# A change to a kernel

A Trainium2 kernel in Tile. Each change is traced through the code before it is run; then its result is given, and at the end why.

## The inputs

From the reference program:

~~~python
D_MODEL = 1024
BATCH = 1
SEQ = 256
DEPTH = 2
CTX_LEN = 256
GRID_W = 64
S5_W = D_MODEL // 4
S5_GC = 16
S5_G = S5_W // S5_GC
S5_P = 64
MLA_H = D_MODEL // 128
MLA_NOPE = 64
MLA_ROPE = 32
MLA_V = 64
MLA_QR = D_MODEL // 4
MLA_KVR = D_MODEL // 8
MLA_W = MLA_H * MLA_V
MLA_SCALE = (MLA_NOPE + MLA_ROPE) ** -0.5
ROPE_AXIS = MLA_ROPE // 2
ROPE_BASE = 10000.0
Q_BLOCK = 128
ML_H = D_MODEL // 256
ML_D = 64
ML_W = ML_H * ML_D
ML_CHUNK = 64
ML_CONV = 3
MIX_W = S5_W + MLA_W + ML_W
IN_SIZES = (S5_W, MLA_QR, MLA_KVR, MLA_ROPE, ML_W, ML_W, ML_W, ML_W, 4 * ML_H)
N_IN = sum(IN_SIZES)
N_EXPERTS = 64
TOP_K = 8
N_EXPERT_GROUPS = 8
TOP_GROUPS = 4
EPG = N_EXPERTS // N_EXPERT_GROUPS
EXPERT_F = D_MODEL // 4
SHARED_F = D_MODEL // 4
ROUTED_SCALE = 2.5
ROUTE_BLOCK = 128
DEEPNORM_ALPHA = (2 * DEPTH) ** 0.25
DEEPNORM_BETA = (8 * DEPTH) ** -0.25
LN_EPS = 1e-5
kernel_name = 'hybrid_s5_mla_mlstm_moe_diffusion_trunk'
_first_inputs = setup_inputs
~~~

The reference program's inputs, by name, type and shape:

~~~text
x: float32 [1, 256, 1024]
c: float32 [1, 1024]
ctx: float32 [1, 256, 1024]
c_ctx: float32 [1024]
ada_w: float32 [2, 1024, 6144]
ada_b: float32 [2, 6144]
w_in: float32 [2, 1024, 1712]
s5_lambda_re: float32 [2, 2, 16, 64]
s5_lambda_im: float32 [2, 2, 16, 64]
s5_log_step: float32 [2, 2, 16]
s5_b_re: float32 [2, 2, 16, 64, 16]
s5_b_im: float32 [2, 2, 16, 64, 16]
s5_c_re: float32 [2, 2, 16, 16, 64]
s5_c_im: float32 [2, 2, 16, 16, 64]
s5_d: float32 [2, 256]
s5_glu_w: float32 [2, 256, 256]
s5_glu_b: float32 [2, 256]
mla_q_norm: float32 [2, 256]
mla_w_q_up: float32 [2, 256, 768]
mla_kv_norm: float32 [2, 128]
mla_w_kv_up: float32 [2, 128, 1024]
ml_conv_w: float32 [2, 3, 512]
ml_conv_b: float32 [2, 512]
ml_gate_b: float32 [2, 4, 4]
ml_norm_g: float32 [2, 256]
w_out: float32 [2, 1024, 1024]
ln1_g: float32 [2, 1024]
ln1_b: float32 [2, 1024]
ln2_g: float32 [2, 1024]
ln2_b: float32 [2, 1024]
router_w: float32 [2, 1024, 64]
router_bias: float32 [2, 64]
exp_w_gate: float32 [2, 64, 1024, 256]
exp_w_up: float32 [2, 64, 1024, 256]
exp_w_down: float32 [2, 64, 256, 1024]
sh_w_gate: float32 [2, 1024, 256]
sh_w_up: float32 [2, 1024, 256]
sh_w_down: float32 [2, 256, 1024]
~~~

## The kernel

This version passes the check below. Parts that the changes do not touch are left out, as marked.

~~~python
import math
from contextlib import ExitStack
import numpy as np
import concourse.bass as bass
import concourse.tile as tile
from concourse import mybir
from concourse.bass import ds
F32 = mybir.dt.float32
BF16 = mybir.dt.bfloat16
I32 = mybir.dt.int32
AF = mybir.ActivationFunctionType
OP = mybir.AluOpType
# ... lines 13 to 16 left out
D = 1024
DEPTH = 2
NT = 512
TOK = (512, 256)
# ... lines 21 to 36 left out
def _constants():
    p = np.arange(128)
    parts = {}
    parts["ident"] = np.eye(128)
# ... lines 41 to 50 left out
    cs, sn = np.zeros((32, 256)), np.zeros((32, 256))
    for dd in range(32):
        ang = (row if dd < 16 else col) * inv[dd % 8]
        cs[dd] = np.cos(ang.astype(np.float64))
        sn[dd] = np.sin(ang.astype(np.float64)) * (-1 if (dd % 16) < 8 else 1)
    parts["cos"] = np.tile(cs, (4, 1))
# ... lines 57 to 71 left out
        live = np.zeros((128, len(u["tiles"])))
        for k, t in enumerate(u["tiles"]):
# ... lines 74 to 78 left out
    off, cols, at = {}, [], 0
    for k, v in parts.items():
        v = np.asarray(v, np.float32)
        off[k] = (at, v.shape[1])
        cols.append(v)
        at += v.shape[1]
    return np.ascontiguousarray(np.concatenate(cols, 1)), off
def prep(inp):
# ... lines 87 to 89 left out
    o["x"] = f["x"].reshape(256, D)
    o["ctx"] = f["ctx"].reshape(256, D)
    cc = np.stack([f["c"].reshape(D), f["c_ctx"]], 1)
# ... lines 93 to 98 left out
    sw = np.concatenate([np.arange(8, 16), np.arange(0, 8), np.arange(24, 32), np.arange(16, 24)])
    w = np.concatenate([u, mv, qc, kvc, mq, mk, kr, kr[:, :, sw], g, mo], 2)
    rows = lambda a, n: a.reshape(L, -1, n, 128, a.shape[2]).transpose(0, 1, 3, 2, 4).reshape(L, -1, 128, n * a.shape[2])
# ... lines 102 to 118 left out
    wq = np.concatenate([nope, rope.reshape(L, 256, 256), rope[..., sw].reshape(L, 256, 256)], 2)
# ... lines 120 to 138 left out
    def pack(wg, wu, wd):
        lead = wg.shape[:-2]
# ... lines 141 to 150 left out
    live = [list(x) if isinstance(x, tuple) else [x, 1] for x in streams]
# ... lines 152 to 166 left out
class Carve:
    def __init__(self, at):
        self.at, self.n, self.got = at, 0, {}
    def tile(self, shape, dt, name):
        if name not in self.got:
            n = math.prod(shape[1:])
            self.got[name] = self.at[:, self.n:self.n + n]
            self.n += n
            assert self.n <= self.at.shape[1]
        a = self.got[name]
        if len(shape) == 4:
            a = a.rearrange("p (a b c) -> p a b c", a=shape[1], b=shape[2])
        return a if dt == F32 else a.bitcast(dt)
def zipper(*gens):
    live = list(gens)
    while live:
        for g in list(live):
            if next(g, g) is g:
# ... lines 185 to 187 left out
def plan(l):
# ... lines 189 to 194 left out
    for q, kind in ((8, "X"), (7, "A"), (6, "B"), (5, "C"), (4, "L")):
        for r in left[q]:
            if q == 4:
                unit(kind, [r], [[(r, 0, 0, 128, caps[r])]])
                continue
            full, rest = (r, 0, 0, 128, 128), caps[r] - 128
            if q == 8:
                unit(kind, [r], [[full], [(r, 128, 0, 128, rest)]])
                continue
# ... lines 204 to 210 left out
    for r in left[3]:
        o = left[1].pop(0)
        unit("D", [r, o], [[(r, 0, 0, 96, caps[r]), (o, 0, 96, 32, caps[o])]])
# ... lines 214 to 227 left out
class Trunk:
    def __init__(self, ctx, tc, d, dbg=None):
# ... lines 230 to 236 left out
        self.cst = self.cp.tile([128, CST.shape[1]], F32, name="cst")
# ... lines 238 to 243 left out
        self.modd = [self.dram.tile([4, 2, D], F32, name=f"modd{l}") for l in range(DEPTH)]
        self.modc = [self.cp.tile([128, 16, 2], F32, name=f"modc{l}") for l in range(DEPTH)]
        self.x1 = [self.dram.tile([NT, D], F32, name=f"x1d{l}") for l in range(DEPTH)]
        self.x2 = self.dram.tile([NT, D], F32, name="x2d")
        self.fd = self.dram.tile([TOK[0], D], F32, name="fd")
        self.Y = [[self.dram.tile([TOK[l], D], F32, name=f"Y{l}{j}") for j in range(2)] for l in range(DEPTH)]
# ... lines 250 to 259 left out
    def c(self, name, rows=slice(0, 128)):
        a, n = COFF[name]
        return self.cst[rows, a:a + n]
    def bank(self, name="mm"):
        return self.psum.tile([128, 512], F32, name=name, tag="mm")
    def tpose(self, out, in_):
        self.nc.tensor.transpose(out, in_, self.c("ident")[:in_.shape[0], :in_.shape[0]])
# ... lines 267 to 280 left out
    def clear_y(self, l):
        for y in self.Y[l]:
# ... lines 283 to 301 left out
        ps = self.bank("ada")
# ... lines 303 to 332 left out
    def mod_row(self, pool, l, part, m, name):
        t = pool.tile([128, D], F32, name=name)
# ... lines 335 to 349 left out
    def ln_sums(self, pool, x, sums, spare, name):
        nc = self.nc
        nm = pool.tile([128, 2], F32, name=name + "nm")
        nc.vector.tensor_scalar(out=nm[:, 1:2], in0=sums, scalar1=-D ** -1.5, scalar2=None, op0=OP.mult)
        nc.vector.tensor_scalar(out=nm[:, 0:1], in0=sums, scalar1=-1.0 / D, scalar2=None, op0=OP.mult)
        rs = pool.tile([128, 3], F32, name=name + "rs")
        nc.scalar.activation(spare, x, AF.Square, bias=nm[:, 1:2], scale=D ** -0.5, accum_out=rs[:, 2:3])
# ... lines 357 to 363 left out
    def ln_load(self, l, i):
        xt = self.lp.tile([128, D], F32, name="xt", bufs=4)
        self.nc.sync.dma_start(xt, self.x_src(l, i))
        return xt
    def ln_apply(self, i, xt, src=None):
        src = xt if src is None else src
        mv, rs, nb = self.ln_stats(self.lp, src, f"a{i}")
        self.nc.scalar.activation(xt, src, AF.Identity, bias=nb, scale=rs[:, 0:1])
    def ln_turn(self, xt):
        out = []
        for k4 in range(2):
            ps = self.bank("hT")
            for k in range(4):
                self.tpose(ps[:, k * 128:(k + 1) * 128], xt[:, (k4 * 4 + k) * 128:(k4 * 4 + k + 1) * 128])
# ... lines 378 to 389 left out
    def proj_T(self, w, hT, col, m, n0, base=0, name="pT"):
        ps = self.bank(name)
# ... lines 392 to 396 left out
    def proj_N(self, w, hT, col, n, i, name="pN"):
        ps = self.bank(name)
# ... lines 399 to 403 left out
    def exact_exp(self, out, x, pool, shape, name):
        v = self.nc.vector
        t = lambda n, dt=F32: pool.tile(shape, dt, name=name + n)
# ... lines 407 to 422 left out
        z, at, out = self.pz, 0, {}
# ... lines 424 to 428 left out
    def s5_base(self, l, tp):
# ... lines 430 to 448 left out
        k, r, sn, s2, cs = t("k"), t("r"), t("sn"), t("s2"), t("cs")
# ... lines 450 to 461 left out
        tt(cs, s2, s2, OP.mult)
        v.tensor_scalar(out=cs, in0=cs, scalar1=-2.0, scalar2=1.0, op0=OP.mult, op1=OP.add)
        nc.gpsimd.memset(PW[:, 0, :, 0], 1.0)
        nc.gpsimd.memset(PW[:, 1, :, 0], 0.0)
        tt(PW[:, 0, :, 1], er, cs, OP.mult)
# ... lines 467 to 484 left out
        are, aim = PW[:, 0, :, 1], PW[:, 1, :, 1]
# ... lines 486 to 505 left out
        cr, ci = cs, sn
# ... lines 507 to 529 left out
    def s5_tables(self, l, sp, tp, turns):
# ... lines 531 to 544 left out
        def products(q, MT):
            g = slice(4 * q, 4 * q + 4)
            for m in range(2):
                ps = self.bank("m1")
                for j in range(4):
                    self.tpose(ps[:, j * 128:(j + 1) * 128], MT[:, m, j, :])
# ... lines 551 to 553 left out
            for m in range(2):
                for j in range(4):
                    for dr in range(2):
                        rw = slice(64 * dr, 64 * dr + 64)
# ... lines 558 to 581 left out
        for q in range(4):
            g = slice(4 * q, 4 * q + 4)
# ... lines 584 to 588 left out
            X, Y = kX, kY
            tt(X, pr, cr, OP.mult)
            tt(Y, pi, ci, OP.mult)
            tt(KT[0][:, g], X, Y, OP.subtract)
            X, Y = kX, kY
            tt(X, pr, ci, OP.mult)
            tt(Y, pi, cr, OP.mult)
            v.scalar_tensor_tensor(out=KT[1][:, g], in0=X, scalar=-1.0, in1=Y, op0=OP.mult, op1=OP.subtract)
# ... lines 597 to 599 left out
            X, Y = mX, mY
            gt(X, rr, br, OP.mult)
            gt(Y, ri, bi, OP.mult)
            gt(v4(0), X, Y, OP.subtract)
            X, Y = mX, mY
            gt(X, rr, bi, OP.mult)
            gt(Y, ri, br, OP.mult)
            gt(v4(1), X, Y, OP.add)
# ... lines 608 to 634 left out
    def s5_main(self, l, tb, U, mp, cat, l_out):
# ... lines 636 to 641 left out
        def states(q):
            g = slice(4 * q, 4 * q + 4)
# ... lines 644 to 648 left out
            X = ps.rearrange("p (m g n) -> p m g n", m=2, g=4)
# ... lines 650 to 653 left out
            Y = mp.tile([128, 2, 4, 65], F32, name="Y", bufs=2)
            nc.gpsimd.memset(Y[:, :, :, 0], 0.0)
            w = lambda z: z.rearrange("p g (s n) -> p g s n", s=2)
            for m, op in enumerate((OP.add, OP.subtract)):
                tt(Y[0:64, m, :, 1:65], A[0:64, m], B[0:64, 1 - m], op)
                tt(w(Y[64:128, m, :, 1:65])[:, :, :, ::-1], w(A[64:128, m]), w(B[64:128, 1 - m]), op)
            E = mp.tile([128, 2, 4, 65], F32, name="E", bufs=2)
            for m in range(2):
                v.tensor_tensor_scan(out=E[:, m].rearrange("p g n -> p (g n)"), data0=dec[:, g].rearrange("p g n -> p (g n)"),
                                     data1=Y[:, m].rearrange("p g n -> p (g n)"), initial=0.0, op0=OP.mult, op1=OP.add)
# ... lines 664 to 692 left out
        for hh in range(2):
            ps = self.bank("yT")
            for t4 in range(4):
                self.tpose(ps[:, t4 * 128:(t4 + 1) * 128], y[:, hh * 4 + t4].rearrange("p a c -> p (a c)"))
            for par in range(2):
                nc.scalar.activation(gT[:, par, :, hh * 4:hh * 4 + 4].rearrange("p n t -> p t n"),
# ... lines 699 to 715 left out
    def rms(self, ps_list, gains, n, n0, pool, outs, extra, name):
        nc = self.nc
        ss = self.bank("ss")
        for b, ps in enumerate(ps_list):
# ... lines 720 to 725 left out
        for ps, g, o in zip(ps_list, gains, outs):
            nc.vector.scalar_tensor_tensor(out=o[:, n0:], in0=ps[:, n0:], scalar=g, in1=rs[:, n0:], op0=OP.mult, op1=OP.mult)
    def mla_inputs(self, l, zp, w, hT, last):
        nc = self.nc
        n0 = 256 if last else 0
# ... lines 731 to 734 left out
        ps = self.proj_T(w, hT, KVC, 128, 0)
        self.rms([ps], [col[:, 2:3]], 128, 0, self.zt, [kn], 0.0, "q")
        yield
        ps = []
# ... lines 739 to 743 left out
        ps = self.bank("kr")
        for i in range(4):
            nc.tensor.matmul(ps[64:128, i * 128:(i + 1) * 128], self.krn[:, i], self.c("ident"), start=True, stop=True)
        nc.scalar.copy(kr[64:96, 0:256], ps[64:96, 0:256])
        t1 = self.zt.tile([128, 256], F32, name="kr1")
        nc.vector.tensor_tensor(out=t1[64:96], in0=ps[64:96, 256:], in1=self.c("cos", slice(64, 96)), op=OP.mult)
        nc.vector.tensor_tensor(out=kr[64:96, 256:], in0=ps[96:128, 256:], in1=self.c("sin", slice(96, 128)), op=OP.mult)
        nc.vector.tensor_tensor(out=kr[64:96, 256:], in0=kr[64:96, 256:], in1=t1[64:96], op=OP.add)
        yield
    def mla(self, l, qn, kn, kr, mp, cat, last):
        nc, d, v = self.nc, self.d, self.nc.vector
        n0 = 256 if last else 0
# ... lines 756 to 760 left out
        on = mp.tile([128, 4, 512], F32, name="on")
# ... lines 762 to 766 left out
        def queries(h4):
# ... lines 768 to 775 left out
            for j in range(4):
                h = 4 * h4 + j
                qh[h] = mp.tile([96, NT], F32, name=f"qh{j}")
                r = slice(32 * j, 32 * j + 32)
                v.tensor_tensor(out=qh[h][64:96, 256:], in0=t1[r], in1=t2[r], op=OP.add)
                if not last:
# ... lines 782 to 795 left out
        def scores(it):
# ... lines 797 to 801 left out
            both = self.bank("s") if nk == 2 else None
            for t in range(2):
                qt = seg * 2 + t
                ps = both[:, t * n:(t + 1) * n] if both is not None else self.bank("s")
# ... lines 806 to 811 left out
        def turn(it):
            nk = it["nk"]
            it["pt"] = pt = mp.tile([128, 4, 2, 128], F32, name="pt", bufs=2)
            for t in range(2):
                pp = self.bank("pt")
                for kt in range(nk):
                    self.tpose(pp[:, kt * 128:(kt + 1) * 128], it["pr"][:, t, kt * 128:(kt + 1) * 128])
                (nc.scalar.copy if t else v.tensor_copy)(pt[:, 0:nk, t], pp[:, :nk * 128].rearrange("p (k q) -> p k q", k=nk))
        def outs(it):
            h, seg, nk = it["h"], it["seg"], it["nk"]
            po = self.bank("o")
            for kt in range(nk):
                for t in range(2):
                    nc.tensor.matmul(po[:, t * 64:(t + 1) * 64], it["pt"][:, kt, t], V[:, kt, h * 64:(h + 1) * 64],
                                     start=kt == 0 and t == 0, stop=kt == nk - 1 and t == 1)
            for t in range(2):
                o, a, sc = on[:, seg * 2 + t, h * 64:(h + 1) * 64], po[:, t * 64:(t + 1) * 64], it["sm"][:, t, 2:3]
# ... lines 829 to 838 left out
        items = [dict(h=h, seg=seg, nk=4 if seg else 2) for h in range(8) for seg in ((1,) if last else (1, 0))]
# ... lines 840 to 856 left out
        for qt in range(2 if last else 0, 4):
            ps = self.bank("oT")
            for b in range(4):
                self.tpose(ps[:, b * 128:(b + 1) * 128], on[:, qt, b * 128:(b + 1) * 128])
            (nc.scalar.copy if qt % 2 else v.tensor_copy)(cat[:, 0:4, qt * 128:(qt + 1) * 128], ps.rearrange("p (b n) -> p b n", b=4))
            yield
    def ml_conv(self, l, zp, w, hT, last):
# ... lines 864 to 866 left out
        for b in (2, 3, 0, 1):
            isq = b < 2
            n0 = 256 if (last and isq) else 0
# ... lines 870 to 875 left out
            sl = slice(n0 // 256, 2)
# ... lines 877 to 886 left out
    def gates(self, mp):
        nc, v = self.nc, self.nc.vector
        tt = lambda o, a, b, op: v.tensor_tensor(out=o, in0=a, in1=b, op=op)
        ps = self.bank("gT")
        for i in range(4):
            self.tpose(ps[:, i * 128:(i + 1) * 128], self.gpad[:, i].rearrange("p a b -> p (a b)"))
        G = mp.tile([128, NT], F32, name="G")
        nc.scalar.activation(G, ps, AF.Identity, bias=self.cols[:, 19:20])
# ... lines 895 to 906 left out
        def scan(out, data, pre, init, op0, op1):
            fw, bw = slice(0, 32), slice(32, 64)
            v.tensor_tensor_scan(out=out[fw], data0=pre[fw], data1=data[fw], initial=init, op0=op0, op1=op1)
            a, b = slice(0, 256), slice(256, 512)
# ... lines 911 to 922 left out
        ps = self.bank("amT")
        for c in range(4):
            self.tpose(ps[:, c * 128:(c + 1) * 128], AM[:, c * 128:(c + 1) * 128])
# ... lines 926 to 928 left out
        ps = self.bank("bmT")
        for c in range(4):
            self.tpose(ps[:, c * 64:(c + 1) * 64], bm[:, c * 128:(c + 1) * 128])
# ... lines 932 to 938 left out
        for r, o in ((slice(64, 96), 127), (slice(96, 128), 0)):
            tt(de[r], mv[r, :, o:o + 1].to_broadcast([32, 4, 8]), self.c("d8", r)[:, None, :].to_broadcast([32, 4, 8]), OP.mult)
        ps = self.bank("mo")
# ... lines 942 to 963 left out
    def mlstm(self, l, qT, kT, va, og, mp, cat, last):
# ... lines 965 to 968 left out
        for i in range(0, 4, 2):
            ps = self.bank("kkT")
            for c in range(2):
                for p2 in range(2):
                    self.tpose(ps[:, c * 256 + p2 * 128:c * 256 + p2 * 128 + 128], kT[p2][:, (i + c) * 128:(i + c + 1) * 128])
# ... lines 974 to 996 left out
        def weights(c):
            cs = slice(c * 128, (c + 1) * 128)
            st = [self.bank("sT") for _ in range(2)]
            for h in (0, 2, 1, 3):
                r = slice(64 * (h % 2), 64 * (h % 2) + 64)
                nc.tensor.matmul(st[h % 2][:, (h // 2) * 128:(h // 2) * 128 + 128], kT[h // 2][r, cs], qT[h // 2][r, cs], start=True, stop=True)
            for x in range(2):
                pm = self.bank("mb")
                for h in range(4):
                    row = 64 + 32 * x + h
                    lhs = self.c("ident", slice(64, 128))[:, row:row + 1].to_broadcast([64, 128])
                    nc.tensor.matmul(pm[:, h * 128:(h + 1) * 128], lhs, AM[64:128, cs], start=True, stop=True)
# ... lines 1009 to 1018 left out
        def outputs(c):
            hs[c] = mp.tile([128, 4, 64], F32, name="hs", bufs=3)
            for x in range(2):
# ... lines 1022 to 1027 left out
                if n:
# ... lines 1029 to 1031 left out
                    for k in range(2):
                        r = slice(64 * k, 64 * k + 64)
# ... lines 1034 to 1052 left out
        def norm(c):
# ... lines 1054 to 1070 left out
            for b in range(2):
                self.tpose(ps[:, b * 128:(b + 1) * 128], hf[:, b * 128:(b + 1) * 128])
            nc.scalar.copy(cat[:, 4:6, c * 128:(c + 1) * 128], ps[:, 0:256].rearrange("p (b n) -> p b n", b=2))
            yield
        chunks = range(2 if last else 0, 4)
# ... lines 1076 to 1081 left out
    def pool(self, es, name, bufs=1, **k):
        return es.enter_context(self.tc.tile_pool(name=name, bufs=bufs, **k))
# ... lines 1084 to 1096 left out
            self.hT = self.pool(self.hs, f"h{l}").tile([128, 8, NT], F32, name="hT")
# ... lines 1098 to 1107 left out
    def mixer(self, l):
        nc, d, tc = self.nc, self.d, self.tc
        last = l == DEPTH - 1
# ... lines 1111 to 1120 left out
        hT = self.hT
# ... lines 1122 to 1171 left out
        def gos():
            for i in range(4):
                n = 80 if last and i < 2 else 336
# ... lines 1175 to 1180 left out
        def rest():
            gens = dict(C=lambda: self.ml_conv(l, zp, w, hT, last), A=lambda: self.gates(self.gp), M=lambda: self.mla_inputs(l, zp, w, hT, last))
# ... lines 1183 to 1186 left out
            for grp in pace("rest", l, ("G", "CAM")):
                if pace("zip", l, 1):
# ... lines 1189 to 1199 left out
        def projections():
            with tc.tile_pool(name=f"s5u{l}", bufs=1) as up:
                yield from uvs(up)
            yield from rest()
        def states():
            yield from self.s5_tables(l, sp, tp, self.turns)
            ps_.close()
            yield from self.s5_main(l, self.tb, U, P(mps, "s5m", side="right"), cat5, last)
# ... lines 1208 to 1224 left out
        mla = self.mla(l, self.qn, self.kn, self.kr, mp1, cat2, last)
        ml = self.mlstm(l, self.qT, self.kT, va, og, mp2, cat2, last)
        x, y, z = pace("D", l, (2, 2, 1))
# ... lines 1228 to 1244 left out
    def post(self, l, cat, pp, mq, fT, sw):
        nc, d = self.nc, self.d
        v = nc.vector
        last = l == DEPTH - 1
        wo = self.wo
        tiles = (2, 3) if last else (0, 1, 2, 3)
        xts = {}
        def fetch(i):
            xts[i] = pp.tile([128, D], F32, name="pxt", bufs=2)
            nc.sync.dma_start(xts[i], self.x_src(l, i))
        g1, sh, sc = {}, {}, {}
        gn, bs = (pp.tile([128, D], F32, name=f"ln1{n}") for n in "gb")
        rw = pp.tile([128, 512], F32, name="rw")
        for m in (0,) if last else (1, 0):
            g1[m] = self.mod_row(pp, l, 2, m, f"g1{m}")
# ... lines 1260 to 1264 left out
            sc[m] = self.mod_row(pp, l, 4, m, f"sc2{m}")
            sh[m] = self.mod_row(pp, l, 3, m, f"sh2{m}")
            if len(g1) == 1:
                nc.sync.dma_start(rw, d["router_w"][l])
        nc.sync.dma_start(sw, d["sh_w"][l].rearrange("p (c f) -> p c f", c=6))
# ... lines 1270 to 1278 left out
        def norm(at):
# ... lines 1280 to 1282 left out
            t = pp.tile([128, D], F32, name="pt", bufs=2)
            for n in range(2):
                cs = slice(n * 512, (n + 1) * 512)
                v.tensor_tensor(out=t[:, cs], in0=st[at][n], in1=g1[m][:, cs], op=OP.mult)
            sums = pp.tile([128, 2], F32, name="sums", bufs=2)
            v.scalar_tensor_tensor(out=t, in0=xt, scalar=ALPHA, in1=t, op0=OP.mult, op1=OP.add, accum_out=sums[:, 0:1])
            x1 = pp.tile([128, D], F32, name="x1", bufs=2)
            self.ln_rows(x1, t, *self.ln_sums(pp, t, sums[:, 0:1], x1, "p"), gn, bs, accum_out=sums[:, 1:2])
            nc.sync.dma_start(self.x1[l][i * 128:(i + 1) * 128, :], x1)
            f = pp.tile([128, D], F32, name="f", bufs=2)
            nm, rs = self.ln_sums(pp, x1, sums[:, 1:2], f, "p2")
            v.scalar_tensor_tensor(out=f, in0=x1, scalar=nm, in1=sc[m], op0=OP.add, op1=OP.mult)
            v.scalar_tensor_tensor(out=f, in0=f, scalar=rs, in1=sh[m], op0=OP.mult, op1=OP.add)
            if not last:
                nc.sync.dma_start(self.fd[at * 128:(at + 1) * 128, :], f)
# ... lines 1298 to 1300 left out
        def score(at):
            f = st[at]
            for hh in range(2):
                ps = self.bank("fT")
                for k in range(4):
                    self.tpose(ps[:, k * 128:(k + 1) * 128], f[:, (hh * 4 + k) * 128:(hh * 4 + k + 1) * 128])
                o = fT[:, hh * 4:hh * 4 + 4, at * 128:(at + 1) * 128]
                (v.tensor_copy if hh else nc.scalar.copy)(o, ps.rearrange("p (k n) -> p k n", k=4))
            for k in range(8):
                nc.tensor.matmul(lg[:, at * 64:(at + 1) * 64], fT[:, k, at * 128:(at + 1) * 128], rw[:, k * 64:(k + 1) * 64],
                                 start=k == 0, stop=k == 7)
        nt = len(tiles)
# ... lines 1313 to 1315 left out
        for at in range(min(3, nt)):
# ... lines 1317 to 1320 left out
        for at in range(nt):
            if at + 1 == nt:
                for x in range(len(self.gu)):
                    weave(self.shared_gu(self.gu[x], fT, sw, x))
# ... lines 1325 to 1329 left out
            self.choose(l, at, lg, pp)
            if last:
                self.parts(at, st[at], pp, mq)
        return lg, tiles
    def parts(self, i, f, pp, mq):
        nc, v = self.nc, self.nc.vector
        fb = self.fb[i] = mq.tile([128, 3, D], BF16, name=f"fb{i}")
        r = pp.tile([128, D], F32, name="frest", bufs=2)
# ... lines 1338 to 1342 left out
    def choose(self, l, i, lg, pp):
        nc, v = self.nc, self.nc.vector
        tt = lambda o, a, b, op: v.tensor_tensor(out=o, in0=a, in1=b, op=op)
        T = lambda name, *shape: pp.tile([128, *shape], F32, name=name)
# ... lines 1347 to 1367 left out
    def route(self, l, rp, mq, tiles, lg, fT):
        nc, d, v = self.nc, self.d, self.nc.vector
        nt = len(tiles)
        tt = lambda o, a, b, op: v.tensor_tensor(out=o, in0=a, in1=b, op=op)
        T = lambda name, shape=(nt, 64), dt=F32, pool=rp, rows=128: pool.tile([rows, *shape], dt, name=name)
        ga, sel, selb = self.G, self.pos1, self.selb
        pg = self.bank("gaT")
        for i in range(nt):
            self.tpose(pg[0:64, i * 128:(i + 1) * 128], ga[:, i])
# ... lines 1377 to 1385 left out
        h = slice(0, 64)
# ... lines 1387 to 1394 left out
        ps = self.bank("rank")
# ... lines 1396 to 1413 left out
        pp = self.bank("pos")
        for i in range(nt):
            for j in range(i + 1):
                nc.tensor.matmul(pp[:, i * 64:(i + 1) * 64], self.trib if j == i else self.onesb, selr[:, j], start=j == 0, stop=j == i)
        v.scalar_tensor_tensor(out=pos1, in0=pp[:, :nt * 64].rearrange("p (i r) -> p i r", i=nt), scalar=1.0, in1=selr, op0=OP.add, op1=OP.mult)
# ... lines 1419 to 1428 left out
        def spill():
# ... lines 1430 to 1443 left out
            for i in range(nt):
                self.tpose(ps[0:64, i * 128:(i + 1) * 128], cf[:, i])
# ... lines 1446 to 1449 left out
    def slots(self, l, units, rp, mq):
        nc, v = self.nc, self.nc.vector
        nt = self.pos1.shape[1]
        ps = self.bank("slot")
        at = 0
        todo = []
        for u in units:
            for t in u["tiles"]:
                segs = t["segs"]
                n, rk, m = len(segs), sorted(x[0] for x in segs), max(x[2] + x[3] for x in segs)
                by = slice(rk[0], rk[-1] + 1, rk[1] - rk[0] if n > 1 else 1)
                t["oh"] = oh = rp.tile([128, nt, 128], BF16, name="oneh", bufs=12 if l else 3)
                lot = [segs] if [x[0] for x in segs] == rk and len({x[1:4:2] for x in segs}) == 1 else [[x] for x in segs]
                for x in lot:
                    k, (r, base, col, w, _) = len(x), x[0]
                    ov = oh[:, :, col:col + k * w].rearrange("p i (r s) -> p i r s", r=k)
                    sh = [128, nt, k, w]
                    ps1 = self.pos1[:, :, by] if k > 1 else self.pos1[:, :, r:r + 1]
                    v.tensor_tensor(out=ov, in0=self.c("iota1")[:, None, None, base:base + w].to_broadcast(sh),
                                    in1=ps1[:, :, :, None].to_broadcast(sh), op=OP.is_equal)
                for i in range(nt):
                    nc.tensor.matmul(ps[0:m, at:at + 5 * n], oh[:, i, 0:m], self.tg[:, i, by, :], start=i == 0, stop=i == nt - 1)
                todo.append((t, [(rk.index(r), col, w) for r, _, col, w, _ in segs], at))
                at += 5 * n
        assert at <= 512
        gi = mq.tile([128, len(todo)], I32, name="gi", bufs=8)
        gf = mq.tile([128, len(todo)], F32, name="gf", bufs=8)
        si = mq.tile([64, len(todo) * 4], I32, name="si", bufs=8)
        gc = mq.tile([128, len(todo)], F32, name="gc", bufs=8)
        k = 0
        while k < len(todo):
            _, lay, a = todo[k]
            e = k
            while e < len(todo) and todo[e][1] == lay:
                e += 1
            m, n = e - k, len(lay)
            q = ps[:, a:a + 5 * n * m].rearrange("p (t r c) -> p t r c", t=m, r=n)
            for j, (z, col, w) in enumerate(lay):
                r = slice(col, col + w)
                v.tensor_reduce(out=gf[r, k:e], in_=q[r, :, z, 0:2], axis=AX.X, op=OP.add)
                v.tensor_scalar(out=gi[r, k:e], in0=gf[r, k:e], scalar1=4096.0, scalar2=self.c(f"dcol{l}", r), op0=OP.add, op1=OP.min)
                v.tensor_reduce(out=gc[r, k:e], in_=q[r, :, z, 2:5], axis=AX.X, op=OP.add)
                if j:
                    v.tensor_copy(si[0:w, (j * len(todo)) + k:(j * len(todo)) + e], gi[r, k:e])
            for c in range(k, e):
                t = todo[c][0]
                t["gi"], t["gc"], t["gf"] = gi[:, c:c + 1], gc[:, c:c + 1], gf[:, c:c + 1]
                t["si"] = [gi[:, c:c + 1]] + [si[:, j * len(todo) + c:j * len(todo) + c + 1] for j in range(1, n)]
            k = e
    def shared_gu(self, gu, fT, sw, i):
        for k in range(8):
            self.nc.tensor.matmul(gu, fT[:, k, i * 128:(i + 1) * 128], sw[:, k // 2, (k % 2) * 512:(k % 2) * 512 + 512],
                                  start=k == 0, stop=k == 7)
            if k % 2:
                yield
    def shared(self, l, fT, acc, rp, sw, nt):
        nc, v = self.nc, self.nc.vector
        h = {}
        def down(i):
            ht = self.turn_hidden(h.pop(i), 128, rp)
            yield
            for n in range(2):
                po = self.bank("dn")
                for b in range(2):
                    nc.tensor.matmul(po, ht[:, b], sw[:, 4 + b, n * 512:(n + 1) * 512], start=b == 0, stop=b == 1)
                (v.tensor_copy if n else nc.scalar.copy)(acc[:, i, n * 512:(n + 1) * 512], po)
                yield
        for i in range(nt):
            if i < len(self.gu):
                gu = self.gu[i]
            else:
                gu = self.bank("gu")
                yield from self.shared_gu(gu, fT, sw, i)
            h[i] = self.glu(gu, 128, rp)
            yield
# ... lines 1525 to 1530 stand in the diff
        for _ in range(3 if nt == 2 else 6):
            yield
        for z in range(2 * len(rows)):
            ps = self.bank("row")
            k = slice(0, 2 * len(rows))
            nc.tensor.matmul(ps, self.c("ident", k)[:, z:z + 1].to_broadcast([k.stop, 128]), sw[k, 5, 0:512], start=True, stop=True)
            (v.tensor_copy if z % 2 else nc.scalar.copy)(sw[:, z // 2, (z % 2) * 512:(z % 2) * 512 + 512], ps)
            yield
    def glu(self, gu, m, rp):
        nc = self.nc
        sg = rp.tile([128, 256], F32, name="sg", bufs=3)
        h = rp.tile([128, 256], F32, name="hh", bufs=3)
        nc.scalar.activation(sg[0:m], gu[0:m, 0:256], AF.Silu)
        nc.vector.tensor_tensor(out=h[0:m], in0=gu[0:m, 256:512], in1=sg[0:m], op=OP.mult)
        return h
    def turn_hidden(self, h, m, rp):
        ps = self.bank("hT")
        for b in range(2):
            self.tpose(ps[:, b * 128:b * 128 + m], h[0:m, b * 128:(b + 1) * 128])
        ht = rp.tile([128, 2, 128], F32, name="hT", bufs=4)
        self.nc.vector.tensor_copy(ht[:, :, 0:m], ps[:, 0:256].rearrange("p (b n) -> p b n", b=2)[:, :, 0:m])
        return ht
    def experts(self, l, units, mq, rp, ring, merge):
        nc, d, v = self.nc, self.d, self.nc.vector
        wt = d["exp_w"]
        NR = ring.shape[1]
        part = lambda u, cs: [(u, r, c) for c in cs for r in u["ranks"]]
        seq = []
        for i, u in enumerate(units):
            seq += part(u, range(4))
            if i:
                seq += part(units[i - 1], (4, 5))
        seq += part(units[-1], (4, 5))
        regs = {}
        state = dict(load=0, use=0, add=0)
        def load():
            q = state["load"]
            if q >= len(seq):
                return
            u, r, c = seq[q]
            state["load"] += 1
            dst = ring[:, q % NR, :]
            if c == 0:
                vl = lambda at, mx, why: nc.values_load(self.idt[0:1, at:at + 1], engines=[ET.SP], min_val=0, max_val=mx,
                                                        skip_runtime_bounds_check_because=why)
                regs[r] = (vl(r, 63, "an expert's number"), vl(64 + r, 512, "a count of tokens") if q + 24 >= NR else None)
            e, n = regs[r]
            kw = {} if q < NR else dict(cond=n > 0)
            nc.sync.dma_start(dst, wt[l * 64:(l + 1) * 64][ds(e, 1), c].rearrange("e p f -> (e p) f"), **kw)
        def start_loads():
            for _ in range(NR):
                load()
        self.start_loads = start_loads
        yield
        def use():
            q = state["use"]
            state["use"] += 1
            return ring[:, q % NR, :]
        def gather(u):
            if l:
                return
            for t in u["tiles"]:
# ... lines 1593 to 1595 left out
                for (_, _, col, _, cap), si in zip(t["segs"], t["si"]):
                    nc.gpsimd.indirect_dma_start(out=x[col:col + cap], out_offset=None, in_=self.fd,
                                                 in_offset=bass.IndirectOffsetOnAxis(ap=si[0:cap], axis=0),
                                                 bounds_check=TOK[l] - 1, oob_is_err=False)
        def transp(u):
            for t in u["tiles"]:
                m = t["m"]
                xt = self.xtp.tile([128, 8, 128], F32, name="xT", bufs=4)
                for hh in range(2):
                    ps = self.bank("xT")
                    for k in range(4):
                        cs = slice((hh * 4 + k) * 128, (hh * 4 + k + 1) * 128)
                        o = ps[:, k * 128:k * 128 + m]
                        if l == 0:
                            self.tpose(o, t["x"][0:m, cs])
                        else:
                            parts = [(i, z) for i in self.fb for z in range(3)]
                            for at, (i, z) in enumerate(parts):
                                nc.tensor.matmul(o, self.fb[i][:, z, cs], t["oh"][:, i, 0:m], start=at == 0, stop=at + 1 == len(parts))
                    o, a = xt[:, hh * 4:hh * 4 + 4, 0:m], ps.rearrange("p (k n) -> p k n", k=4)[:, :, 0:m]
                    (nc.scalar.copy if hh else v.tensor_copy)(o, a)
                t["xt"] = xt
        def pieces(u, t):
            if len(t["segs"]) == 1:
                return [(0, slice(0, t["m"]), {})]
            out = []
            one = 64 if all(w % 64 == 0 for _, _, _, w, _ in t["segs"]) else 32
            for r, _, col, w, _ in t["segs"]:
                for c0 in range(col, col + w, one):
                    out.append((u["ranks"].index(r), slice(c0, c0 + one), dict(tile_position=(0, c0))))
            return out
        def gate_up(u):
            for t in u["tiles"]:
# ... lines 1629 to 1631 left out
                for t in u["tiles"]:
# ... lines 1633 to 1638 left out
        def down(u):
            nr = len(u["ranks"])
            ws = [use() for _ in range(2 * nr)]
            for t in u["tiles"]:
                po = [self.bank("dn") for _ in range(2)]
                for b in range(2):
                    for n in range(2):
                        for j, r, kw in pieces(u, t):
                            nc.tensor.matmul(po[n][r, :], t["ht"][:, b, r], ws[b * nr + j][:, n * 512:(n + 1) * 512],
                                             start=b == 0, stop=b == 1, **kw)
                m = t["m"]
                xo = rp.tile([128, D], F32, name="xo", bufs=4)
                nc.scalar.activation(xo[0:m, 0:512], po[0][0:m], AF.Identity, scale=t["gc"][0:m])
                v.tensor_scalar(out=xo[0:m, 512:1024], in0=po[1][0:m], scalar1=t["gc"][0:m], scalar2=None, op0=OP.mult)
                if l and u is units[-1]:
                    t["xo"] = xo
                    continue
                for (_, _, col, _, cap), si in zip(t["segs"], t["si"]):
                    y = self.Y[l][state["add"] % 2]
                    state["add"] += 1
                    nc.gpsimd.indirect_dma_start(out=y, out_offset=bass.IndirectOffsetOnAxis(ap=si[0:cap], axis=0),
                                                 in_=xo[col:col + cap], in_offset=None, compute_op=OP.add,
                                                 bounds_check=TOK[l] - 1, oob_is_err=False)
            for _ in range(2 * nr):
                load()
        n = len(units)
        for k in range(3):
            self.slots(l, [units[k]], rp, mq)
            yield
            if k < 2:
                gather(units[k])
        yield
        transp(units[0])
        yield
        self.slots(l, units[3:5], rp, mq)
        for i in range(n + 1):
            if i < n:
                u = units[i]
                if i + 2 < n:
                    gather(units[i + 2])
                gate_up(u)
                for t in u["tiles"]:
                    t["h"] = self.glu(t["gu"], t["m"], rp)
                if i + 1 < n:
                    transp(units[i + 1])
                if i == 2:
                    self.spill()
            if i:
                down(units[i - 1])
            if i < n:
                for t in u["tiles"]:
                    t["ht"] = self.turn_hidden(t["h"], t["m"], rp)
                if i + 5 < n:
                    self.slots(l, [units[i + 5]], rp, mq)
            yield
            if i >= n - MERGE:
                next(merge, None)
        for _ in merge:
            pass
    def merging(self, l, acc, sw, spare, tiles):
        nc, v = self.nc, self.nc.vector
        for i, t in enumerate(tiles):
            nc.sync.dma_start(spare[:, i * D:(i + 1) * D] if i < 3 else sw[:, 4], self.x1[l][t * 128:(t + 1) * 128])
        yield
        for i, t in enumerate(tiles):
            a, x = acc[:, i], spare[:, i * D:(i + 1) * D] if i < 3 else sw[:, 4]
            v.tensor_tensor(out=a, in0=a, in1=sw[:, 2 if t >= 2 else 3], op=OP.mult)
            v.scalar_tensor_tensor(out=a, in0=x, scalar=ALPHA, in1=a, op0=OP.mult, op1=OP.add)
            yield
    def fold(self, l, u, rp, acc, sw, tiles):
        nc, v = self.nc, self.nc.vector
        nt = len(tiles)
        for k, t in enumerate(u["tiles"]):
            m = t["m"]
            at = rp.tile([128, 1], F32, name="at", bufs=2)
            v.tensor_tensor(out=at[0:m], in0=t["gf"][0:m], in1=self.c(f"live{l}")[0:m, k:k + 1], op=OP.mult)
            t["back"] = self.xtp.tile([128, 8, 128], F32, name="xT", bufs=4)
            v.tensor_scalar(out=t["back"][0:m, 0:nt], in0=self.c("iota1")[0:m, 0:nt * 128].rearrange("p (a b) -> p a b", a=nt),
                            scalar1=-4097.0, scalar2=at[0:m], op0=OP.add, op1=OP.is_equal)
        for i in range(nt):
            t2 = sw[:, 4 + i % 2]
            for n in range(2):
                ps, cs = self.bank("fold"), slice(n * 512, (n + 1) * 512)
                for x, t in enumerate(u["tiles"]):
# ... lines 1723 to 1753 stand in the diff
                sg = rp.tile([128, 256], F32, name="sg", bufs=3)
                h = rp.tile([128, 256], F32, name="hh", bufs=3)
                nc.scalar.activation(sg, gu[:, 0:256], AF.Silu)
                v.tensor_tensor(out=h, in0=gu[:, 256:512], in1=sg, op=OP.mult)
                ps = self.bank("hT")
                ht = rp.tile([128, 2, 128], F32, name="hT", bufs=4)
                for b in range(2):
                    self.tpose(ps[:, b * 128:(b + 1) * 128], h[:, b * 128:(b + 1) * 128])
                v.tensor_copy(ht, ps[:, 0:256].rearrange("p (b n) -> p b n", b=2))
                for n2 in range(2):
                    po = self.bank("dn")
# ... lines 1765 to 1770 stand in the diff
                    v.tensor_tensor(out=a, in0=a, in1=t, op=OP.add)
    def moe(self, l, mq, fT, sw, lg, tiles, spare):
        nc, d, v = self.nc, self.d, self.nc.vector
        last = l == DEPTH - 1
        nt = len(tiles)
        units = plan(l)
        acc = self.pz[:, 2048:].rearrange("p (i n) -> p i n", i=nt) if last else mq.tile([128, nt, D], F32, name="acc")
        with ExitStack() as es:
            rp = es.enter_context(self.tc.tile_pool(name=f"moe{l}", bufs=1))
            if l == 0:
                self.xg = [rp.tile([128, D], F32, name=f"xg{i}") for i in range(5)]
                for x in self.xg:
                    nc.gpsimd.memset(x, 0.0)
            ring = rp.tile([128, 18 if last else 13, 1024], F32, name="ring")
            self.xn = 0
            early = iter(())
            if not last:
                early = self.turns = self.s5_base(l + 1, Carve(spare))
            merge = chain(early, self.merging(l, acc, sw, spare, tiles))
            work = self.experts(l, units, mq, rp, ring, merge)
            next(work)
            with self.tc.tile_pool(name=f"route{l}", bufs=1) as tp:
                sh = self.shared(l, fT, acc, rp, sw, nt)
                beside(self.route(l, tp, mq, tiles, lg, fT), sh)
            self.xtp = es.enter_context(self.tc.tile_pool(name=f"xtp{l}", bufs=1))
            beside(work, chain(sh, early), 1 if last else 2)
# ... lines 1797 to 1825 stand in the diff
        x2 = acc[:, i]
        nm, rs = self.ln_sums(pp, a, sums[:, 0:1], x2, f"c{i}")
        yield
        self.ln_rows(x2, a, nm, rs, sw[:, 0], sw[:, 1], **({} if last else dict(accum_out=sums[:, 1:2])))
        nc.sync.dma_start(d["out"][(t - 2) * 128:(t - 1) * 128] if last else self.x2[t * 128:(t + 1) * 128], x2)
        if not last:
            xt = self.lp.tile([128, D], F32, name="xt", bufs=4)
            nm, rs = self.ln_sums(pp, x2, sums[:, 1:2], xt, f"a{t}")
            nb = pp.tile([128, 1], F32, name=f"nb{t}")
            v.tensor_tensor(out=nb, in0=nm, in1=rs, op=OP.mult)
            nc.scalar.activation(xt, x2, AF.Identity, bias=nb, scale=rs)
            yield
            self.ln_mod(l + 1, t, self.ln_turn(xt), self.hT)
def emit(tc, d, dbg=None, upto=None):
    with ExitStack() as ctx:
        k = Trunk(ctx, tc, d, dbg)
        nc = tc.nc
        k.mhalf = k.cp.tile([128, 1], F32, name="mhalf")
        k.eps6 = k.cp.tile([128, 1], F32, name="eps6")
        k.lnscale = k.cp.tile([128, 1], F32, name="lnscale")
        nc.gpsimd.memset(k.mhalf, -0.5)
        nc.gpsimd.memset(k.eps6, 1e-6)
        nc.gpsimd.memset(k.lnscale, math.log(SCALE))
        k.start()
        k.begin(0)
        for l in range(DEPTH):
            cat = k.mixer(l)
            last = l == DEPTH - 1
            mq = k.c2s.enter_context(tc.tile_pool(name=f"mq{l}", bufs=1, side="right"))
            n = NT // 2 if last else NT
            fT = k.pz[:, :8 * n].rearrange("p (k n) -> p k n", k=8)
            sw = mq.tile([128, 6, 1024], F32, name="sw")
            with tc.tile_pool(name=f"post{l}", bufs=1) as pp:
                lg, tiles = k.post(l, cat, pp, mq, fT, sw)
            k.dbg(f"x1{l}", k.x1[l])
            k.dbg(f"f{l}", k.fd[l])
            k.lay.close()
            k.moe(l, mq, fT, sw, lg, tiles, cat[1].rearrange("p b n -> p (b n)"))
            if not last:
                k.dbg("x2", k.x2)
            k.c2s.close()
_INS = ["x", "ctx", "cT", "ada_w", "ada_b", "ada_bc", "w_uv", "w_qk", "w_mm", "w_go", "s5v", "s5m", "s5d", "glu_w", "glu_b", "w_q", "w_kv", "cols", "ml_g", "w_out",
        "lnp", "router_w", "router_b", "exp_w", "sh_w", "cst"]
def kernel(**inputs):
    import concourse.bacc as bacc
    from concourse.bass_utils import run_bass_kernel_spmd
    nc = bacc.Bacc("TRN2", target_bir_lowering=False, num_devices=1)
    laid = prep(inputs)
    arrays = {f"in_{k}": laid[k] for k in _INS}
    d = {k: nc.dram_tensor(f"in_{k}", laid[k].shape, F32, kind="ExternalInput").ap() for k in _INS}
    d["out"] = nc.dram_tensor("out_0_dram", (256, D), F32, kind="ExternalOutput").ap()
    with tile.TileContext(nc) as tc:
        emit(tc, d)
    r = run_bass_kernel_spmd(nc, [arrays], core_ids=[0])
    return r.results[0]["out_0_dram"].reshape(1, 256, D)
~~~

## The check

Each version is built for the chip and then run in the instruction-level simulator with its race detector on. The run must end, and the outputs must be finite and agree with the reference within bounds. A version can fail by a data race, a semaphore race, a deadlock, NaN or inf, wrong values, a read of memory that it has not written, or a refusal by the build. The simulator fills memory that was never written with NaN and refuses most reads of bytes that still belong to an earlier tile. Tile gives a tile its slot at its first write; tiles of one tag take their slots in the order in which the code first writes them, while other ready work may be reordered; a deadlock over slots is found when the kernel is built.

## Change 1, to the kernel above

~~~diff
--- before.py
+++ after.py
@@ -1525,6 +1525,9 @@
             if i:
                 yield from down(i - 1)
         yield from down(nt - 1)
+        if l == 0:
+            self.spilled(l, fT, acc, sw, rp, sw)
+            yield
         rows = [self.d["lnp"][l, 2], self.d["lnp"][l, 3], self.modd[l][3, 0], self.modd[l][3, 1]][:4 if nt > 2 else 3]
         for z, row in enumerate(rows):
             nc.sync.dma_start(sw[2 * z:2 * z + 2, 5, 0:512], row.rearrange("(h n) -> h n", h=2))
@@ -1723,31 +1726,22 @@
                     nc.tensor.matmul(ps, t["back"][0:t["m"], i], t["xo"][0:t["m"], cs], start=x == 0, stop=x + 1 == len(u["tiles"]))
                 v.tensor_tensor(out=t2[:, cs], in0=ps, in1=sw[:, 2 if tiles[i] >= 2 else 3, cs], op=OP.mult)
             v.tensor_tensor(out=acc[:, i], in0=acc[:, i], in1=t2, op=OP.add)
-    def spilled(self, l, fT, acc, sw, rp, ring, tiles):
+    def spilled(self, l, fT, acc, sw, rp, place, tiles=None):
         nc, d, v, tc = self.nc, self.d, self.nc.vector, self.tc
-        nt = len(tiles)
+        nt = acc.shape[1]
         eng = [ET.SP, ET.PE, ET.DVE, ET.Activation, ET.Pool]
-        fr, ft = ring[:, 6], ring[:, 7].rearrange("p (k n) -> p k n", k=8)
         n = nc.values_load(self.ovl[0:1, 128:129], engines=eng, min_val=0, max_val=64, skip_runtime_bounds_check_because="a count of ranks")
         with tc.For_i(0, n, 1) as q:
             vl = lambda at, why: nc.values_load(self.ovl[0:1, ds(q + at, 1)] if at else self.ovl[0:1, ds(q, 1)], engines=[ET.SP], min_val=0,
                                                 max_val=63, skip_runtime_bounds_check_because=why)
             e, r = vl(0, "an expert's number"), vl(64, "a rank")
-            w = ring[:, 0:6, :]
+            w = place[:, 0:6, :]
             for c in range(6):
                 nc.sync.dma_start(w[:, c], d["exp_w"][l * 64:(l + 1) * 64][ds(e, 1), c].rearrange("e p f -> (e p) f"))
             co = rp.tile([128, nt], F32, name="spc")
             nc.sync.dma_start(co, self.cod[l][ds(r, 1), :nt * 128].rearrange("o (i p) -> (o p) i", p=128))
             for i in range(nt):
-                if l:
-                    ft = fT[:, :, i * 128:(i + 1) * 128]
-                else:
-                    nc.sync.dma_start(fr, self.fd[i * 128:(i + 1) * 128])
-                    for hh in range(2):
-                        ps = self.bank("xT")
-                        for k in range(4):
-                            self.tpose(ps[:, k * 128:(k + 1) * 128], fr[:, (hh * 4 + k) * 128:(hh * 4 + k + 1) * 128])
-                        v.tensor_copy(ft[:, hh * 4:hh * 4 + 4], ps.rearrange("p (k n) -> p k n", k=4))
+                ft = fT[:, :, i * 128:(i + 1) * 128]
                 gu = self.bank("gu")
                 for k in range(8):
                     nc.tensor.matmul(gu, ft[:, k], w[:, k // 2, (k % 2) * 512:(k % 2) * 512 + 512], start=k == 0, stop=k == 7)
@@ -1765,6 +1759,9 @@
                     for b in range(2):
                         nc.tensor.matmul(po, ht[:, b], w[:, 4 + b, n2 * 512:(n2 + 1) * 512], start=b == 0, stop=b == 1)
                     a = acc[:, i, n2 * 512:(n2 + 1) * 512]
+                    if tiles is None:
+                        v.scalar_tensor_tensor(out=a, in0=po, scalar=co[:, i:i + 1], in1=a, op0=OP.mult, op1=OP.add)
+                        continue
                     t = sw[:, 5, n2 * 512:(n2 + 1) * 512]
                     v.scalar_tensor_tensor(out=t, in0=po, scalar=co[:, i:i + 1], in1=sw[:, 2 if tiles[i] >= 2 else 3, n2 * 512:(n2 + 1) * 512],
                                            op0=OP.mult, op1=OP.mult)
@@ -1797,29 +1794,34 @@
             weave(sh)
             if last:
                 self.fold(l, units[-1], rp, acc, sw, tiles)
-            self.spilled(l, fT, acc, sw, rp, ring, tiles)
-            if last:
-                bufs = [spare[:, i * D:(i + 1) * D] for i in range(nt)]
+                self.spilled(l, fT, acc, sw, rp, ring, tiles)
+                bufs = [(spare[:, i * D:(i + 1) * D], ring[:, 8 + i]) for i in range(nt)]
                 self.combined(l, tiles, bufs, acc, sw, rp)
                 return
         if not last:
             self.begin(l + 1)
         with self.tc.tile_pool(name=f"comb{l}", bufs=1) as pp:
-            bufs = [spare[:, i * D:(i + 1) * D] if i < 3 else sw[:, 4] for i in range(nt)]
+            two = [sw[:, 5], pp.tile([128, D], F32, name="y1")]
+            bufs = [(spare[:, i * D:(i + 1) * D] if i < 3 else sw[:, 4], two[i % 2]) for i in range(nt)]
             self.combined(l, tiles, bufs, acc, sw, pp)
     def combined(self, l, tiles, bufs, acc, sw, pp):
         weave(*(self.combine(l, i, t, pp, bufs[i], acc, sw, 2 * i, len(tiles)) for i, t in enumerate(tiles)))
     def combine(self, l, i, t, pp, a, acc, sw, lag, nt):
         nc, d, v = self.nc, self.d, self.nc.vector
         last = l == DEPTH - 1
-        nc.sync.dma_start(a, self.Y[l][0][i * 128:(i + 1) * 128])
-        yield
-        nc.gpsimd.dma_start(a, self.Y[l][1][i * 128:(i + 1) * 128], accum_op=OP.add)
+        a, b = a
+        for z, y in zip((a, b), self.Y[l]):
+            nc.sync.dma_start(z, y[i * 128:(i + 1) * 128])
+        yield
         for _ in range(lag):
             yield
         if l == 0 and i == 1:
             self.fetch(l + 1)
-        v.tensor_tensor(out=a, in0=a, in1=sw[:, 2 if t >= 2 else 3], op=OP.mult)
+        for n in range(2):
+            ps, cs = self.bank("both"), slice(n * 512, (n + 1) * 512)
+            for z in (a, b):
+                nc.tensor.matmul(ps, self.c("ident"), z[:, cs], start=z is a, stop=z is b)
+            v.tensor_tensor(out=a[:, cs], in0=ps, in1=sw[:, 2 if t >= 2 else 3, cs], op=OP.mult)
         yield
         sums = pp.tile([128, 2], F32, name="sums", bufs=nt)
         v.scalar_tensor_tensor(out=a, in0=a, scalar=1.0, in1=acc[:, i], op0=OP.mult, op1=OP.add, accum_out=sums[:, 0:1])
~~~

### Trace

1. The diff, in order.
- `shared`: at layer 0, after the last `down`, it calls `self.spilled(l, fT, acc, sw, rp, sw)` and yields once, before the `rows` DMAs into `sw[..., 5, 0:512]`.
- `spilled`: `ring` becomes `place`, `nt` comes from `acc.shape[1]`, `fr` and the transpose path go, and `ft` is always a slice of `fT`.
- `spilled`, end: with `tiles is None`, `acc += po * co` without the gate row.
- `moe`: the late call stays only for the last layer. Each `bufs` entry becomes a pair: at layer 1 `spare` and `ring[:, 8 + i]`, at layer 0 `spare` or `sw[:, 4]` and `two[i % 2]`, with `two = [sw[:, 5], y1]`.
- `combine`: two sync loads, no accumulating DMA, and two identity matmuls per half into a bank "both" of tag "mm". The gate multiply reads that bank.

2. Algebra of the early spill. The old code added `po * co * gate` after `merging` had formed `acc * gate + ALPHA * x1`. The new code adds `po * co` into `acc`, which `merging` later multiplies by `sw[:, 2]` or `sw[:, 3]`. `merge = chain(early, self.merging(...))` is advanced only for `i >= n - MERGE`, and `sh` must come first for the gate rows to be in `sw`, as before. The two forms agree.

3. Does the loop overwrite shared weights still needed? `w = place[:, 0:6, :]` is all six rows of `sw`. The last reader, `down(nt - 1)`, reads `sw[:, 4 + b, ...]` and stands earlier in program order, so Tile orders the loads behind it. The `rows` DMAs and identity matmuls stand after the loop. The path with `t = sw[:, 5, ...]` is skipped by `continue` when `tiles` is None, so `w[:, 5]` is not spoiled between its uses. This closes.

4. Operands of the loop. With nt = 4, `fT` is `pz[:, :4096]` viewed as `[128, 8, 512]`, so `ft[:, k]` is `[128, 128]` and token tile i is in place. `score` wrote it with the transposed f of every tile. The VectorE update has one PSUM input `po`, a `[128, 1]` scalar and one SBUF input `acc`, all from partition 0. Legal.

5. Is `self.ovl` written before `spilled` reads it? `self.spill()` is called in `experts` at i == 2. After `next(work)`, the work steps are three slot steps, a bare one, `transp`, i = 0, i = 1, and i = 2 as the eighth. `beside(work, chain(sh, early), 2)` would give `sh` about 14 steps before that, if each work step comes first. With g banks prefilled in `self.gu`, `shared` yields 4(4 - g) + 4 + 12 times before the call; for g = 2 that is 24, with the call on the 25th resume. The number consumed beside `route`, the body of `beside`, g and the writer of `ovl` are left out. This stays a risk that the printed lines do not decide.

6. Slots around a loop placed in the middle. `hT` has 4 slots, and the unit that has just yielded may hold up to two `t["ht"]`. The loop writes four `hT` tiles, each released by its own two matmul pairs, and at least two slots remain free. In `experts`, `sg` and `hh` are consumed before each yield by `glu` and `turn_hidden`. `bank` tiles of `slots`, `transp` and `down` have their readers emitted before the yield. No cycle appears.

7. The `combine` operands. `for z in (a, b)` iterates over the same objects, so `start=z is a` and `stop=z is b` give start on the first and stop on the second. The Trainium skill (PSUM page) says the first matmul of a group clears the written bits of the bank and a later one adds where the bit is set, so the bank holds a + b. The width 512 fp32 is one bank. The multiply takes one PSUM input and one SBUF input. Legal.

8. Layer 1 pairs: nt = 2, a = `spare[:, 0:D]` and `spare[:, D:2D]`, b = `ring[:, 8]` and `ring[:, 9]`. `ring` has 18 rows, `spilled` uses 0 to 5, and all experts' readers stand earlier. Each tile has its own b. This closes.

9. Layer 0 pairs: nt = 4. The a buffers are `spare` 0, 1, 2 and `sw[:, 4]`, all different. The b buffers are `sw[:, 5]`, `y1`, `sw[:, 5]`, `y1`. Do tiles 0 and 2 use `sw[:, 5]` in turn, or at once? The generator's opening lines are
`for z, y in zip((a, b), self.Y[l]): nc.sync.dma_start(z, y[i * 128:(i + 1) * 128])`, then `yield`, then `for _ in range(lag): yield`. The loads are before the lag.

10. Running `weave` by hand over the four generators, round-robin as the `lag` of 2 * i implies (its body is left out; `zipper` shows that pattern).
- Round 1: i = 0 loads `spare0` and `sw[:, 5]` from Y01 rows 0–127; i = 1 loads `spare1` and `y1` with rows 128–255; i = 2 loads `spare2` and `sw[:, 5]` with rows 256–383; i = 3 loads `sw[:, 4]` and `y1` with rows 384–511.
- Round 2: i = 0, lag 0, issues its matmuls on `spare0` and `sw[:, 5]`.
The matmuls of i = 0 come after the load of i = 2 in program order.

11. Does anything keep the first contents? `sw[:, 5]` is a slice of one tile and `y1` is one tile made once, so no second slot exists. Tile orders the write of i = 2 behind the write of i = 0, then the read behind the later write. So there is no race: tile 0 deterministically sums Y0 rows 0–127 with Y1 rows 256–383. Tile 1, lag 2, reads `y1` in round 4, holding rows 384–511 instead of 128–255. Tiles 2 and 3 are right.

12. Does it reach the output? Tiles 0 and 1 go to `self.x2` and through `ln_mod` into `self.hT` of layer 1. They are the context tokens, whose keys, values and recurrent states feed the outputs of tiles 2 and 3. `experts` alternates `state["add"] % 2`, so Y1 carries about half of the routed contributions. All values are finite, but every context row gets another token's half.

13. Space: `y1` adds 4 KiB in `comb0`, whose total cannot be formed from the printed lines.

14. Forecast. The reuse of two b buffers by four tiles whose loads all precede the first read is fixed by program order and gives finite, wrong context rows at layer 0. The early read of `ovl` is only possible. Wrong values rank first, the residual doubt being the unseen `weave` and the size of the deviation at the output.

Verdict before the run: it gives wrong values (chance of passing: 10 in 100).

### Result

The version deadlocked.

~~~text
DeadlockException: Deadlock detected!
Tile oneh_5010 (needed by I-5011, InstTensorTensor from kernel.py::1468) is waiting for a slot of tag 'oneh' (without tag= or offset=, a tile's tag is its name) of pool 'moe0' (bufs=3); all of that tag's slots are held by oneh_4698, oneh_4841, oneh_5004.
Tile hT_4531 (needed by I-4491, BassTileLoopBlock from kernel.py::1734) is waiting for a slot of tag 'hT' (without tag= or offset=, a tile's tag is its name) of pool 'moe0' (bufs=4); only 1 of that tag's slots is held (by hT_4464), but this control-flow block can't start until as many are free as its body uses.
If the tiles on a line above must be live at the same time, raise bufs= for their tag or give some of them another tag.
  line 1879, in kernel: with tile.TileContext(nc) as tc:
~~~

## Trying a fix

Step 6 found free slots, but the block must reserve what its whole body uses. The message's `hT_4531` is waited for by the loop block I-4491. The four passes over `i` write four `hT` tiles against `bufs=4`, and one slot is held by `hT_4464`. That holder is likely a unit's `t["ht"]`: `experts` yields with it live, and its reader, the next `down`, stands behind the loop and first writes banks of tag `mm`, whose tiles take their slots in code order behind the body's, so each waits for the other. The `oneh` line is the consequence: readers behind the loop free none of its 3 slots. The early call in `shared` set this off. The body must need fewer slots: one `ht` before the inner loop costs no space. The slips of steps 9 to 11 need mending too, and step 5's risk goes with them: `self.spill()` must precede the early call, and the b loads of tiles 2 and 3 must follow the reads by tiles 0 and 1.

~~~diff
--- before.py
+++ after.py
@@ -1527,4 +1527,5 @@
         yield from down(nt - 1)
         if l == 0:
+            self.spill()
             self.spilled(l, fT, acc, sw, rp, sw)
             yield
@@ -1685,5 +1686,5 @@
                 if i + 1 < n:
                     transp(units[i + 1])
-                if i == 2:
+                if l and i == 2:
                     self.spill()
             if i:
@@ -1741,4 +1742,5 @@
             co = rp.tile([128, nt], F32, name="spc")
             nc.sync.dma_start(co, self.cod[l][ds(r, 1), :nt * 128].rearrange("o (i p) -> (o p) i", p=128))
+            ht = rp.tile([128, 2, 128], F32, name="hT", bufs=4)
             for i in range(nt):
                 ft = fT[:, :, i * 128:(i + 1) * 128]
@@ -1751,5 +1753,4 @@
                 v.tensor_tensor(out=h, in0=gu[:, 256:512], in1=sg, op=OP.mult)
                 ps = self.bank("hT")
-                ht = rp.tile([128, 2, 128], F32, name="hT", bufs=4)
                 for b in range(2):
                     self.tpose(ps[:, b * 128:(b + 1) * 128], h[:, b * 128:(b + 1) * 128])
@@ -1811,8 +1812,11 @@
         last = l == DEPTH - 1
         a, b = a
-        for z, y in zip((a, b), self.Y[l]):
-            nc.sync.dma_start(z, y[i * 128:(i + 1) * 128])
-        yield
-        for _ in range(lag):
+        nc.sync.dma_start(a, self.Y[l][0][i * 128:(i + 1) * 128])
+        if i < 2:
+            nc.sync.dma_start(b, self.Y[l][1][i * 128:(i + 1) * 128])
+        yield
+        for k in range(lag):
+            if i > 1 and k == lag - 2:
+                nc.sync.dma_start(b, self.Y[l][1][i * 128:(i + 1) * 128])
             yield
         if l == 0 and i == 1:
~~~

The body now uses one `hT` slot, and the message shows three free, so the block can start. Tile 2 loads its b in round 4 after the read of round 2, and tile 3 in round 6 after round 4. The spill precedes its loop at layer 0. What remains is unseen: the pools and state that `spill` uses, whether all banks of tag `mm` are free at the loop, and the room for `y1`. These weigh against an otherwise likely pass. Chance of passing: 66 in 100.

The patched version passed the check.

The pass confirms that one `ht` made before the inner loop lets the block start; the patched version was not run on a chip. The patch cures the fault for the check and keeps the early call. It gives up separate `hT` slots for the token tiles in both layers' loops, and the early loads of b for tiles 2 and 3. Another tag for the body's `hT` would also do, given room. No run tested the move of `self.spill()` or the split b loads alone. That `hT_4464` is a unit's tile is, as the try says, only likely.

## Why change 1 failed

The message supplies the deciding rule, here for the `hT` tiles made in the loop's body: the control-flow block can't start until as many of that tag's slots are free as its body uses. Before the change the loop stood after `beside`, `weave(sh)` and, at the last layer, `fold`, so every earlier `hT` reader was already emitted and all four slots could come free.

The b buffers follow another rule, which no run showed at fault: where tiles share one buffer, a load emitted before an earlier tile's read replaces what that read finds, and Tile's ordering keeps it so without a race.

On a chip. The build stops while the instructions are being ordered, so no program exists and nothing reaches a chip.

The trace in hindsight. Step 6 went wrong. It allowed that a unit "may hold up to two `t["ht"]`", then said "at least two slots remain free" and closed with "No cycle appears." It assumed that the loop takes slots one at a time, as straight code does. The printed `yield` after `t["ht"] = self.turn_hidden(...)`, with the reader in the following step, showed that a tile could be live across the loop.

Steps 9 to 11 name a second fault, which was not run, because the build stopped first. The patched version does not have it if `weave`, whose body is left out, takes turns as step 10 assumes: the later b loads then stand behind the earlier reads. Step 14 ranked it first although a build failure comes earlier. Step 5's worry about `self.ovl` was settled by the first result: the kernel was traced past the early loop's load of `self.ovl`, which only `self.spill()` makes. The patched version calls `self.spill()` just before the early loop, so its pass says nothing about the old order.

To carry over. When a `tc.For_i` is moved among interleaved generators, count for each tag the slots its whole unrolled body uses, and check that the tiles of that tag that the body does not use and whose readers are emitted after the loop leave at least that many slots free. A body that uses all of `bufs` tolerates no other tile of that tag whose reader has to wait for the loop.
